# A change to a kernel

A Trainium2 kernel in raw Bass. Each change is traced through the code before it is run; then its result is given, and at the end why.

## The inputs

From the reference program:

~~~python
D_MODEL = 1024
BATCH = 1
SEQ = 512
DEPTH = 1
CHUNK = 64
N_LEFT_CHUNKS = 8
BAND = (N_LEFT_CHUNKS + 1) * CHUNK
A_HEADS = 8
A_HEAD_DIM = 64
A_WIDTH = A_HEADS * A_HEAD_DIM
REL_CLIP = 256
B_HEADS = 8
B_HEAD_DIM = 64
B_WIDTH = B_HEADS * B_HEAD_DIM
IDX_HEADS = 8
IDX_DIM = 32
TOPK_MAX = 256
Q_BLOCK = 128
ROPE_THETA = 500000.0
ROT_DIM_B = B_HEAD_DIM // 4
ROT_DIM_IDX = IDX_DIM // 4
EPS = 1e-6
NEG = -1e30
SPLIT_SIZES = (
    A_WIDTH, A_WIDTH, A_WIDTH, A_WIDTH,
    B_WIDTH, B_HEAD_DIM, B_HEAD_DIM, B_WIDTH,
    IDX_HEADS * IDX_DIM, IDX_DIM, IDX_HEADS,
    D_MODEL, D_MODEL,
)
IN_WIDTH = sum(SPLIT_SIZES)
DEPTH_2 = 2
N_MIXERS = 2
N_A_LAYERS = (DEPTH_2 + 1) // 2
N_B_LAYERS = DEPTH_2 // 2
HG_HEADS = 6
HG_KDIM = 128
HG_VDIM = 128
HG_CHUNK = 64
HG_F = HG_HEADS * HG_KDIM
HG_V = HG_HEADS * HG_VDIM
MLA_HEADS = 6
MLA_Q_LORA = 384
MLA_KV_LORA = 256
MLA_NOPE = 128
MLA_ROPE = 64
MLA_QK = MLA_NOPE + MLA_ROPE
MLA_VDIM = 128
ROPE_THETA_2 = 10000.0
MIX_W = 768
def setup_inputs(seed=0):
    out = dict(first_inputs(seed))
    for name, value in second_inputs(seed + 1).items():
        if name != "x":
            out[name + "_2"] = value
    return out
def setup_inputs(seed=0):
    import zlib
    import numpy as np
    out = dict(_drawn_inputs(seed))
    spreads = {}
    factors = {'norm_gain': 3.452,
     'b_merge': 8.0,
     'rel_bias': 5.569,
     'mix_norm_g_2': 3.402,
     'ffn_norm_g_2': 2.84,
     'mem_norm_g_2': 8.0,
     'mem_q_norm_g_2': 8.0,
     'mem_k_norm_g_2': 8.0,
     'conv_b_2': 2.913,
     'hg_lb_logits_2': 2.902,
     'hg_out_norm_g_2': 4.622,
     'mla_qa_norm_g_2': 8.0,
     'mla_kva_norm_g_2': 8.0,
     'mla_q_norm_g_2': 8.0,
     'mla_k_norm_g_2': 8.0}
    for name, (base, spread) in spreads.items():
        noise = np.random.default_rng([zlib.crc32(name.encode()), seed]).standard_normal(out[name].shape)
        drawn = base * np.exp(spread * noise) if base else spread * noise
        out[name] = __import__('jax').numpy.asarray(drawn.astype(out[name].dtype))
    for name, factor in factors.items():
        out[name] = (out[name] * factor).astype(out[name].dtype)
    return out
~~~

## The kernel

This version passes the check below. Parts that the changes do not touch are left out, as marked.

~~~python
import itertools
from contextlib import ExitStack
import numpy as np
import concourse.bass as bass
from concourse import mybir
F32 = mybir.dt.float32
F32R = mybir.dt.float32r
I32 = mybir.dt.int32
I8 = mybir.dt.int8
ALU = mybir.AluOpType
ACT = mybir.ActivationFunctionType
P = 128
# ... lines 13 to 25 left out
IDXD = 32
# ... lines 27 to 44 left out
class Job:
    def __init__(self, slabs, banks, kts, empties):
        self.slabs, self.banks, self.kts, self.empties = slabs, banks, kts, empties
        self.done = slabs[-1] + 1
    def bank(self, t=0):
        return PLACE[self.banks[t]]
def plan_stream():
    jobs, emptied, place, before, n, u, at_ = {}, [], [], [], 0, 0, 0
# ... lines 53 to 67 left out
    for k in ("vbiw", "iq0", "iq1", "ikb"):
# ... lines 69 to 134 left out
JOBS, EMPTIED, PLACE, BEFORE, NSLAB = plan_stream()
# ... lines 136 to 174 left out
def build(nc, stream, xt_in, memt_in, pars, convp, consts, rope_tabs, toep, masks8, resets, cz_in, pos_in, out):
    with ExitStack() as ctx:
# ... lines 177 to 182 left out
        def sem(name):
            return ctx.enter_context(nc.semaphore(name))
# ... lines 185 to 215 left out
        IQ = at("IQ", [P, 2, TOK], A0 + 48)
        IK = at("IK", [P, TOK], A0 + 52)
        COSI = at("COSI", [P, TOK], A0 + 54)
        SINI = at("SINI", [P, TOK], A0 + 56)
# ... lines 220 to 227 left out
        IQT = at("IQT", [P, 2, TOK], A0 + 79)
# ... lines 229 to 283 left out
        HALF = [slice(0, DH), slice(DH, P)]
        def keys_and_queries(h, m):
            return bass.AP(tensor=HKQ[:, h, :].tensor, offset=TOK * h,
                           ap=[[2 * HG * TOK, P], [2 * m, TOK // (2 * m)], [HG * TOK + m, 2], [1, m]])
        DBS = ctx.enter_context(nc.psum_tensor("DB", [P, 4, TOK], F32))
        SC = [bank(f"SC{i}") for i in range(2)]
        TB = bank("TB")
        OB = bank("OB")
        DB = [DBS[:, i, :] for i in range(4)] + [TB[:, :]]
        RH = [RS, SB[:, 1, :]]
        LOGIT = (SC[0], SC[1], TB, OB)
        RELU = (SB[:, 0, :], SB[:, 1, :], PB[:, 0, :], PB[:, 1, :])
        SUMS_AT = {"mk": (SC[0], 0), "qm0": (SC[0], 16), "hoa": (TB, 16), "hob": (TB, 32), "hoc": (TB, 40),
                   "qm1": (OB, 12), "qn": (SC[0], 28), "kn": (SC[0], 52)}
        KN0 = HEADS["kn0"][1][0]
        def square_at(idx):
            if idx < KN0:
                return SQ[:, idx % 2, :]
            return (SQ[:, 0, :], SQ[:, 1, :], PB[:, 0, :], PB[:, 1, :])[(idx - KN0) % 4]
        GAIN2 = LBC[:, 8:16]
        GAINQK = LBC[:, 1:2]
        GAINM = [LBC[:, 2 + l:3 + l] for l in range(2)]
        def memory(k):
            return MRAW[k // 4][:, k % 4, :]
        def flat(t):
            return t if len(t.shape) == 2 else t.rearrange("p o n -> p (o n)")
        def col(name, i=0):
            c = COLS[name][0] + i
            return PAR[:, c:c + 1]
        raw_in = [sem(f"raw_in{i}") for i in range(RING)]
        hi_done = sem("hi_done")
        lo_done = sem("lo_done")
        hi_half = sem("hi_half")
        lo_half = sem("lo_half")
        slab_used = sem("slab_used")
        act_emptied = sem("act_emptied")
        dve_emptied = sem("dve_emptied")
        consts_in = sem("consts_in")
        pars_in = sem("pars_in")
        zeros_set = sem("zeros_set")
        col_ready = sem("col_ready")
        xscaled = sem("xscaled")
        tabs_in = sem("tabs_in")
        one_set = sem("one_set")
        x_in = [sem(f"x_in{k}") for k in range(KD)]
        mem_in = sem("mem_in")
        toep_in = [sem(f"toep_in{i}") for i in range(2)]
        hg_in = sem("hg_in")
        pos_ready = sem("pos_ready")
        sq_done = sem("sq_done")
        ss_done = sem("ss_done")
        std_done = sem("std_done")
        rs_ready = sem("rs_ready")
        rs_spread = sem("rs_spread")
        hs_bc = sem("hs_bc")
        kn_root = sem("kn_root")
        hs_rb = sem("hs_rb")
        kpe_sq = sem("kpe_sq")
        kpe_ss = sem("kpe_ss")
        kn_sum = sem("kn_sum")
        kn_std = sem("kn_std")
        lat_sq = sem("lat_sq")
        lat_acc = sem("lat_acc")
        lat_ss = sem("lat_ss")
        kv_var = sem("kv_var")
        kv_std = sem("kv_std")
        kv_bc = sem("kv_bc")
        kv_spread = sem("kv_spread")
        qm_sum = sem("qm_sum")
        qn_sum = sem("qn_sum")
        vb_turned = sem("vb_turned")
        acc_done = sem("acc_done")
        xh_done = sem("xh_done")
        xl_done = sem("xl_done")
        rscaled = sem("rscaled")
        root_sq = sem("root_sq")
        sum_made = sem("sum_made")
        x_back = sem("x_back")
        squared = sem("squared")
        scaled = sem("scaled")
# ... lines 364 to 370 stand in the diff
        roped = sem("roped")
        ilog_done = sem("ilog_done")
        irelu_done = sem("irelu_done")
        iacc_done = sem("iacc_done")
        qk_done = sem("qk_done")
        bm_done = sem("bm_done")
        exp_done = sem("exp_done")
        score_read = sem("score_read")
        o_high = sem("o_high")
        sums_done = sem("sums_done")
        nrm_done = sem("nrm_done")
        tr_done = sem("tr_done")
        pt_done = sem("pt_done")
        pv_done = sem("pv_done")
        o_out = sem("o_out")
        zb_used = sem("zb_used")
        za_gate = sem("za_gate")
        hs_sq = sem("hs_sq")
        hs_ss = sem("hs_ss")
        hs_std = sem("hs_std")
        hs_done = sem("hs_done")
        lb_e = sem("lb_e")
        lb_done = sem("lb_done")
        hf_ln = sem("hf_ln")
        lv_e = sem("lv_e")
        lv_x = sem("lv_x")
        lv_w = sem("lv_w")
        lv_mm = sem("lv_mm")
        lv_cp = sem("lv_cp")
        decays_ready = sem("decays_ready")
        ho_mm = sem("ho_mm")
        ho_out = sem("ho_out")
        cv_i = sem("cv_i")
        cv_c = sem("cv_c")
        cv_s = sem("cv_s")
        g_done = sem("g_done")
        ang_done = sem("ang_done")
        sin_done = sem("sin_done")
        sin_neg = sem("sin_neg")
        dve_chain = sem("dve_chain")
        act_chain = sem("act_chain")
        arena_free = sem("arena_free")
        gain_done = sem("gain_done")
        cv_g = sem("cv_g")
        hg_tanh = sem("hg_tanh")
        out_made = sem("out_made")
        yh_made = sem("yh_made")
        reset_ready = sem("reset_ready")
        out_done = sem("out_done")
        OUT2 = (OB, DB[3])
        EX = (DB[2], DB[3])
        HOUT = (OB[:, :], OB[:, :], DB[0], SC[0][:, :], SC[1][:, :], OB[:, :])
        MOUT = ((OB, OB), (TB, TB))
        SCORE = {"ab": (SC[0], SC[1]), "m0": (SC[0], SC[1]),
                 "lm": (SC[0], SC[1])}
        SHIFT = (SB[:, 0, :], SB[:, 1, :], SQ[:, 0, :], SQ[:, 1, :])
        PROB = (PB[:, 0, :], PB[:, 1, :], PB[:, 2, :], RS[:, :])
        GROUP0 = {"a": 0, "b": 4, "m0": 8, "l": 10, "m1": 10}
        def flipped(s):
            if s["kind"] == "m0":
                return TB[:, :].rearrange("p (e w) -> p e w", e=2), PT[:, 0, :].rearrange("p (e w) -> p e w", e=2)
            return DBS[:, 0:2, 0:s["w"]], PT[:, :, 0:s["w"]]
        def steps_a():
            for p in range(4):
                for i in range(NT):
                    for e in range(2):
                        r = slice(DH * e, DH * e + DH)
                        w = P * (i + 1)
                        h = 2 * p + e
                        yield dict(qk=[(QA[r, p, P * i:P * i + P], KA[r, p, 0:w])], w=w,
                                   bias=TP[:, p % 2, e, TOK - w:TOK],
                                   v=[VA[:, s, DH * h:DH * h + DH] for s in range(i + 1)],
                                   bank=OUT2[p % 2], o=OUT2[p % 2][r, P * i:P * i + P], first=(i == 0 and e == 0), last=(i == NT - 1 and e == 1),
                                   kind="a", grp=p)
        def steps_b():
            for p in range(4):
                for i in range(NT):
                    for e in range(2):
                        r = slice(DH * e, DH * e + DH)
                        w = P * (i + 1)
                        off = {1: 0, 2: 256, 3: 640}.get(i, 0)
                        yield dict(qk=[(QB[r, p, P * i:P * i + P], KBT[r, 0:w])], w=w,
                                   bias=CHB if i == 0 else MB[:, off:off + w],
                                   v=[VB[:, s, :] for s in range(i + 1)],
                                   bank=OUT2[p % 2], o=OUT2[p % 2][r, P * i:P * i + P], first=(i == 0 and e == 0), last=(i == NT - 1 and e == 1),
                                   kind="b", grp=p)
        def steps_m(l):
            q = QM if l == 0 else QM1
            for p in range(2):
                for i in range(NT):
                    for e in range(2):
                        r = slice(DH * e, DH * e + DH)
                        h = 2 * p + e
                        c = 8 * p + 2 * i + e
                        yield dict(rq=RQM[:, c:c + 1], both=RQM[:, c - e:c - e + 2], qk=[(q[r, p, P * i:P * i + P], MKT[l][r, p, :])], w=MEM,
                                   bias=CZ[:, 0:MEM],
                                   v=[MVT[l][:, s, DH * h:DH * h + DH] for s in range(2)],
                                   bank=MOUT[l][p], o=MOUT[l][p][r, P * i:P * i + P], first=(i == 0 and e == 0), last=(i == NT - 1 and e == 1),
                                   kind=f"m{l}", grp=p)
        def steps_l():
            for j in range(0, MLH, 2):
                for i in range(NT):
                    for e in range(2):
                        h, r = j + e, HALF[e]
                        w = P * (i + 1)
                        c = 8 * (h // 2) + 2 * i + h % 2
                        yield dict(rq=HR[:, GROUPS["qn"][0] % 2, c, :],
                                   both=HR[:, GROUPS["qn"][0] % 2, c - e:c - e + 2, 0], qk=[(QN[:, h, P * i:P * i + P], KN[:, h, 0:w]),
                                       (QR[r, h // 2, P * i:P * i + P], KR[r, h // 2, 0:w])], w=w,
                                   bias=CZ[:, TOK - w:TOK],
                                   v=[MV[:, s, P * h:P * h + P] for s in range(i + 1)],
                                   bank=OUT2[e], o=OUT2[e][:, P * i:P * i + P], first=(i == 0), last=(i == NT - 1),
                                   kind="l", grp=h)
        def steps_lm():
            latent, memory_ = list(steps_l()), list(steps_m(1))
            yield from memory_[0:4]
            for j in range(3):
                yield from latent[8 * j:8 * j + 6]
                yield from memory_[4 * j + 4:4 * j + 6]
                yield from latent[8 * j + 6:8 * j + 8]
                yield from memory_[4 * j + 6:4 * j + 8]
        segments, g = {}, 0
        for name, it in (("ab", list(steps_a()) + list(steps_b())), ("m0", list(steps_m(0))),
                         ("lm", list(steps_lm()))):
            for s in it:
                s["g"], s["group"] = g, GROUP0[s["kind"]] + s["grp"]
                s["score"] = SCORE[name][g % 2]
                if s["kind"] == "m1":
                    s["score"] = DB[2][:, MEM * (g % 2):MEM * (g % 2) + MEM]
                earlier = [r["g"] for r in it if r.get("g", g) < g - g % 2 and (name != "lm" or r["kind"] == s["kind"])]
                s["scored"] = max(earlier, default=-1) + 1
                g += 1
            two, first_group = name == "ab", it[0]["group"]
            for s in it:
                if name == "lm":
                    s["left"] = {3: 12, 5: 15}.get(s["grp"], 0) if s["kind"] == "l" else 13 * s["grp"]
                else:
                    s["left"] = s["group"] - (two and s["group"] > first_group)
            segments[name] = list(zip(it[0::2], it[1::2]))
        SCALED0 = segments["m0"][0][0]["g"]
        block = ctx.enter_context(nc.Block())
        @block.sync
        def _(sp):
            sp.dma_start(RAW[:, 0, :], stream[0]).then_inc(raw_in[0], 16)
            for k in range(0, KD, 2):
                sp.dma_start(X[:, k, :], xt_in[k]).then_inc(x_in[k], 16)
                if k == 4:
                    sp.dma_start(RAW[:, 1, :], stream[1]).then_inc(raw_in[1], 16)
            sp.dma_start(CONST[:, :, :], consts).then_inc(consts_in, 16)
            for j in range(2, RING):
                sp.dma_start(RAW[:, j, :], stream[j]).then_inc(raw_in[j], 16)
            for i, t in enumerate((COSI, SINI, COSB, SINB)):
                sp.dma_start(t[:, :], rope_tabs[i]).then_inc(tabs_in, 16)
            sp.dma_start(CZ[:, :], cz_in).then_inc(tabs_in, 16)
            sp.dma_start(CW[:, :, :, :], convp).then_inc(tabs_in, 16)
            def turn_halves(dst, src, at_, head, half, signal):
                for h in range(P // head):
                    a = at_(h)
                    sp.dma_start(dst[head * h:head * h + half], src[a + half:a + 2 * half]).then_inc(signal, 16)
                    sp.dma_start(dst[head * h + half:head * h + 2 * half], src[a:a + half]).then_inc(signal, 16)
# ... lines 531 to 538 stand in the diff
                    turn_halves(KBTT, KBT, lambda h: 0, DH, 8, kb_turned)
                sp.wait_ge(lo_done, n - RING + 1)
                sp.dma_start(RAW[:, n % RING, :], stream[n]).then_inc(raw_in[n % RING], 16)
            with sp.Fori(4, NSLAB // RING) as it:
                for j in range(RING):
                    sp.wait_ge(lo_done, it * RING + (j - RING + 1))
                    sp.dma_start(RAW[:, j, :], stream[bass.ds(it * RING + j, 1)].rearrange("o p n -> (o p) n")
                                 ).then_inc(raw_in[j], 16)
            for n in range(NSLAB // RING * RING, NSLAB):
                sp.wait_ge(lo_done, n - RING + 1)
                sp.dma_start(RAW[:, n % RING, :], stream[n]).then_inc(raw_in[n % RING], 16)
            for m in range(KD):
                sp.wait_ge(dve_emptied, EMPTIED[JOBS[f"dn1{m}"].banks[0]][1])
                sp.dma_start(out[m], X[:, m, :]).then_inc(out_done, 16)
            sp.wait_ge(out_done, 16 * KD)
        @block.gpsimd
        def _(pool):
            def low(j, n):
                s = j % SPLIT
                pool.wait_ge(hi_done, n + 1)
                nc.gpsimd.tensor_tensor(WL[:, s, :], RAW[:, j, :], WH[:, s, :].bitcast(F32),
                                        ALU.subtract).then_inc(lo_done, 1)
            def lows(first, end):
                a, b = -(-first // RING), end // RING
                for n in range(first, a * RING):
                    low(n % RING, n)
                with pool.Fori(a, b) as it:
                    for j in range(RING):
                        low(j, it * RING + j)
                for n in range(b * RING, end):
                    low(n % RING, n)
            def low_in_halves(n):
                a, b = slice(0, SLAB // 2), slice(SLAB // 2, SLAB)
                pool.wait_ge(hi_half, HALVED.index(n) + 1)
                nc.gpsimd.tensor_tensor(WL[:, n % SPLIT, a], RAW[:, n % RING, a], WH[:, n % SPLIT, a].bitcast(F32),
                                        ALU.subtract).then_inc(lo_half, 1)
                pool.wait_ge(hi_done, n + 1)
                nc.gpsimd.tensor_tensor(WL[:, n % SPLIT, b], RAW[:, n % RING, b], WH[:, n % SPLIT, b].bitcast(F32),
                                        ALU.subtract).then_inc(lo_done, 1)
            s0 = JOBS["hg0"].slabs[0]
            nc.gpsimd.memset(QBT[:, :, :], 0.0).then_inc(turn_clear, 1)
            low(0, 0)
            low_in_halves(1)
            lows(2, JOBS["za7"].done + SPLIT)
            lows(JOBS["za7"].done + SPLIT, HALVED[1])
            for n in HALVED[1:-1]:
                low_in_halves(n)
            lows(HALVED[-2] + 1, s0 + 1)
            pool.wait_ge(decays_ready, 1)
            pool.wait_ge(exp_done, segments["m0"][-1][1]["g"] + 1)
            for h in range(HG):
                b = HB[:, h, :]
                for l in range(8):
                    e = SB[:, l % 2, :]
                    if l >= 2:
                        pool.wait_ge(lv_x, 9 * h + l - 1)
                    elif h:
                        pool.wait_ge(lv_x, 9 * h - 2 * (l == 0))
                    if l < 7:
                        m = LEVELS[l]
                        bv = b.rearrange("p (n s m) -> p n s m", s=2, m=m)
                        ev = e.rearrange("p (n s m) -> p n s m", s=2, m=m)
                        ref = bv[:, :, 0, m - 1:m].broadcast_to([P, TOK // (2 * m), m])
                        nc.gpsimd.tensor_tensor(ev[:, :, 1, :], bv[:, :, 1, :], ref, ALU.subtract)
                        nc.gpsimd.tensor_tensor(ev[:, :, 0, :], ref, bv[:, :, 0, :], ALU.subtract).then_inc(lv_e, 1)
                    else:
                        bv = b.rearrange("p (n m) -> p n m", m=P)
                        nc.gpsimd.tensor_tensor(e.rearrange("p (n m) -> p n m", m=P),
                                                bv[:, :, P - 1:P].broadcast_to([P, NT, P]), bv, ALU.subtract).then_inc(lv_e, 1)
                    if h and l == 7:
                        low((s0 + h + 1) % RING, s0 + h + 1)
                    if h == 1 and l == 1:
                        pool.wait_ge(lv_w, 10)
                        low((s0 + 1) % RING, s0 + 1)
            n = JOBS["wo02"].slabs[0]
            low((n - 1) % RING, n - 1)
            low_in_halves(n)
            lows(n + 1, JOBS["uv1"].done + SPLIT)
            lows(JOBS["uv1"].done + SPLIT, NSLAB)
        @block.tensor
        def _(pe):
            mm = nc.tensor.matmul
            def wait_empty(u):
                if BEFORE[u] is not None:
                    who, c = EMPTIED[BEFORE[u]]
                    pe.wait_ge(act_emptied if who == "act" else dve_emptied, c)
# ... lines 625 to 627 left out
            def feature_tiles(name, hi, lo, n=TOK, xready=None, inputs=None):
                job = JOBS[name]
                u = job.banks[0]
# ... lines 631 to 652 left out
            def packed_tiles(name, operands):
# ... lines 654 to 657 left out
                for a, (hi, lo) in enumerate(operands):
                    wait_empty(job.banks[a])
# ... lines 660 to 672 left out
            def token_tiles(name, hi, lo, n, tiles=NT, xready=None):
                job = JOBS[name]
                per = job.kts // len(job.slabs)
                for j, sl in enumerate(job.slabs):
                    s = sl % SPLIT
                    for kk in range(per):
# ... lines 679 to 685 left out
                        for t in range(tiles):
                            if k == 0:
                                wait_empty(job.banks[t])
# ... lines 689 to 772 left out
            def emptied(name, by=act_emptied):
                return by, EMPTIED[JOBS[name].banks[-1]][1]
# ... lines 775 to 807 left out
            for k, _ in enumerate(feature_tiles("iq1", xh, xl)):
# ... lines 809 to 823 left out
            for i in range(1, NT):
                for four in range(IDXH // 4):
                    if n:
                        pe.wait_ge(irelu_done, n)
                    for h in range(4):
                        r = slice(IDXD * h, IDXD * h + IDXD)
                        mm(LOGIT[h][:, 0:P * (i + 1)], IQ[r, four, P * i:P * i + P], IK[r, 0:P * (i + 1)],
# ... lines 831 to 986 left out
            def tail(l, hi, lo, ni, inputs, jobs=range(KD)):
# ... lines 988 to 997 left out
                s0, u0 = ja.slabs[0], ja.banks[0]
                d0 = EMPTIED[u0 - 4][1]
# ... lines 1000 to 1012 left out
                s0, u0 = jd.slabs[0], jd.banks[0]
                d0 = EMPTIED[BEFORE[u0]][1]
# ... lines 1015 to 1108 left out
        def _(act):
# ... lines 1110 to 1131 left out
            def evac(name, dst, func=ACT.Copy, t=0, width=TOK, **kw):
                job_ready(name)
                A(dst, DB[JOBS[name].bank(t)][:, 0:width], func, **kw).then_inc(act_emptied, 1)
# ... lines 1135 to 1223 left out
            A(SQ[0:72, 1, :], DB[JOBS["vbiw"].bank()][0:72, :], ACT.Copy).then_inc(act_emptied, 1)
            norm_std(0)
            evac("iq0", IQ[:, 0, :])
# ... lines 1227 to 1235 left out
            evac("iq1", IQ[:, 1, :])
            job_ready("ikb")
            both = DB[JOBS["ikb"].bank()]
            for a in range(P // IDXD):
                A(IK[IDXD * a:IDXD * a + IDXD, :], both[DH:DH + IDXD, :], ACT.Copy).then_inc(ik_copied, 1)
            for half in HALF:
                last = A(KBT[half, :], both[0:DH, :], ACT.Copy)
            last.then_inc(act_emptied, 1)
# ... lines 1244 to 1265 left out
            for t in range(NT):
                A(VA[:, t, :], DB[JOBS["va"].bank(t)][:, :], ACT.Identity, scale=NR[:, t, :]).then_inc(act_emptied, 1)
# ... lines 1268 to 1272 left out
            act.wait_ge(act_emptied, EMPTIED[JOBS["qb3"].banks[0]][1])
# ... lines 1274 to 1292 left out
            act.wait_ge(act_emptied, EMPTIED[JOBS["za7"].banks[0]][1])
# ... lines 1294 to 1320 left out
            def memory_values(l):
                job_ready(f"mv{l}")
                for t in range(2):
                    A(MVT[l][:, t, :], DB[JOBS[f"mv{l}"].bank(t)][:, 0:MEM], ACT.Identity, scale=ST[:, 28 + t:29 + t]
                      ).then_inc(act_emptied, 1)
            def memory_squares(l):
                for k in range(2):
                    act.wait_ge(dve_emptied, EMPTIED[JOBS[f"mk{l}{k}"].banks[0]][1])
# ... lines 1329 to 1343 left out
            act.wait_ge(act_emptied, EMPTIED[JOBS["qm01"].banks[0]][1])
            for k in range(2):
                head_square(HEADS[f"qm0{k}"][1][0], QM[:, k, :])
            for k in range(HG):
# ... lines 1348 to 1354 left out
                A(HK[:, k, :], b[:, :], ACT.Sigmoid, scale=-1.0).then_inc(act_emptied, 1)
            for k in range(HG):
                act.wait_ge(act_emptied, EMPTIED[JOBS[f"hf{k}"].banks[0]][1])
                A(HB[:, k, :], HB[:, k, :], ACT.Ln, scale=LBC[:, 30 + k:31 + k], bias=LBC[:, 24 + k:25 + k]).then_inc(hf_ln, 1)
            for k in range(HG):
                split_past(f"hq{k}")
                act.wait_ge(rscaled, HG + k + 1)
                A(HQ[:, k, :], DB[JOBS[f"hq{k}"].bank()], ACT.Silu).then_inc(act_emptied, 1)
            def values(k, tiles=range(NT)):
                for t in tiles:
                    A(HV[:, t, 384 * k:384 * k + 384], DB[JOBS[f"hv{k}"].bank(t)][:, 0:384], ACT.Identity,
                      scale=ST[:, 24 + t:25 + t]).then_inc(act_emptied, 1)
# ... lines 1367 to 1385 left out
            act.wait_ge(act_emptied, EMPTIED[JOBS["hv1"].banks[1]][1])
# ... lines 1387 to 1440 left out
            def tail(l, ni):
# ... lines 1442 to 1446 left out
                s0, u0, base = ja.slabs[0], ja.banks[0], FF * l
                with act.Fori(0, FF // 2) as it:
                    for jj in range(2):
# ... lines 1450 to 1458 left out
                        act.wait_ge(dve_emptied, it * 4 + (EMPTIED[u0 + 2 * jj][1]))
# ... lines 1460 to 1475 left out
            def evacuated(name, t=0):
                act.wait_ge(act_emptied, EMPTIED[JOBS[name].banks[t]][1])
# ... lines 1478 to 1514 left out
            for k in range(3):
# ... lines 1516 to 1518 left out
                A(QR[:, k, :], b[:, :], ACT.Identity, scale=col("qn", 1)).then_inc(act_emptied, 1)
# ... lines 1520 to 1536 left out
            def head_values(k):
                act.wait_ge(slab_used, JOBS[f"uv{k}"].done)
                for t in range(NT):
                    A(MV[:, t, 384 * k:384 * k + 384], DB[JOBS[f"uv{k}"].bank(t)][:, 0:384], ACT.Identity,
                      scale=VSCALE[:, t:t + 1]).then_inc(act_emptied, 1)
# ... lines 1542 to 1554 left out
        def _(dve):
# ... lines 1556 to 1587 left out
            def rope(r, x, cos, sin, turned, ready):
                dve.wait_ge(*ready)
                if r:
                    dve.wait_ge(roped, r)
                link(V.tensor_tensor(TMP[:, 0, :], turned, sin, ALU.mult))
                link(V.tensor_tensor(x, x, cos, ALU.mult))
                V.tensor_tensor(x, x, TMP[:, 0, :], ALU.add).then_inc(roped, 1)
# ... lines 1595 to 1647 left out
                        dve.wait_ge(exp_done, g + 1)
                        V.reciprocal(ST[:, 16 + g % 4:17 + g % 4], ST[:, 8 + g % 4:9 + g % 4]).then_inc(sums_done, 1)
                    for s in pair:
                        g, p = s["g"], PROB[s["g"] % 4][:, 0:s["w"]]
                        dve.wait_ge(sums_done, g + 1)
                        V.tensor_scalar(p, p, ST[:, 16 + g % 4:17 + g % 4], None, ALU.mult).then_inc(nrm_done, 1)
                for k in range(n + 4):
                    for _ in range(4 if beside is not None and k >= 2 else 0):
                        next(beside, None)
                    if 2 <= k < n + 2:
                        normalise(seg[k - 2])
                    if k < n:
                        for s in seg[k]:
                            g = s["g"]
                            if s["kind"] == "a" and s["first"]:
                                dve.wait_ge(toep_in[s["grp"] % 2], 16 * (1 + s["grp"] // 2))
                            dve.wait_ge(qk_done, seg[k][1]["g"] + 1 if s["kind"] == "m1" else g + 1)
                            if g >= 4:
                                dve.wait_ge(exp_done, g - 3)
                            least = ST[:, g % 4:g % 4 + 1]
                            last = V.tensor_tensor_reduce(out=SHIFT[g % 4][:, 0:s["w"]], in0=s["score"][:, 0:s["w"]], in1=s["bias"],
                                                          scale=-1.0, scalar=3.0e38, op0=ALU.add, op1=ALU.min, accum_out=least)
                            last.then_inc(score_read if "rq" in s else bm_done, 1)
                        if "rq" in s:
                            dve.wait_ge(score_read, s["g"] + 1 - SCALED0)
                            least = ST[:, s["g"] % 4 - 1:s["g"] % 4 + 1]
                            V.scalar_tensor_tensor(least, least, -1.0, s["both"], ALU.mult, ALU.mult).then_inc(bm_done, 2)
                    if between is not None and k <= n:
                        between(k)
                    if k >= 4:
                        leaving += [group_out(s) for s in seg[k - 4] if s["last"]]
                    if keep and k == n + 3:
                        break
                    while leaving and seg[0][0]["kind"][0] == "m" and next(leaving[0], "left") != "left":
                        pass
                    for _ in range(6 if seg[0][0]["kind"] == "l" else 2):
                        if leaving and next(leaving[0], "left") == "left":
                            leaving.pop(0)
                for group in () if keep else leaving:
                    for _ in group:
                        pass
                dve.wait_ge(tr_done, seg[-1][0]["g"] // 2 + 1)
                return itertools.chain(*leaving)
            V.memset(ST[:, 31:32], 1.0).then_inc(one_set, 1)
            V.memset(PT[:, 0, :], 0.0).then_inc(zeros_set, 1)
            V.memset(IQT[:, :, :], 0.0)
            V.memset(IKT[:, :], 0.0)
            V.memset(KBTT[:, :], 0.0).then_inc(turn_clear, 1)
            dve.wait_ge(pars_in, 16)
            for k in range(KD):
                dve.wait_ge(x_in[k], 16)
                dve.wait_ge(xh_done, k + 1)
                V.scalar_tensor_tensor(XL[:, k, :], X[:, k, :], col("norm_gain", k), XH[:, k, :].bitcast(F32), ALU.mult,
                                       ALU.subtract).then_inc(xl_done, 1)
            for k in range(1, KD):
                add_square(0, k)
            dve.wait_ge(std_done, 1)
            norm_root(0)
            c0 = COLS["lb"][0]
            lg = [PAR[:, c0 + HG * j:c0 + HG * j + HG] for j in range(3)]
            mx, lb, om = LBC[:, 18:24], LBC[:, 24:30], LBC[:, 30:36]
            link(V.tensor_tensor(mx, lg[0], lg[1], ALU.max))
            link(V.tensor_tensor(mx, mx, lg[2], ALU.max))
            for j in range(2):
                link(V.tensor_tensor(LBC[:, 6 * j:6 * j + 6], lg[j], mx, ALU.subtract))
            V.tensor_tensor(LBC[:, 12:18], lg[2], mx, ALU.subtract).then_inc(lb_e, 1)
            link(V.tensor_copy(ROOT0[:, :], SC[1][:, :]))
            V.tensor_scalar(ST[:, 20:24], NR[:, :, 0], float(IDXH ** -0.5 * IDXD ** -0.5), None, ALU.mult).then_inc(col_ready, 1)
            dve.wait_ge(lb_e, 2)
            link(V.tensor_tensor(mx, LBC[:, 0:6], LBC[:, 6:12], ALU.add))
            link(V.tensor_tensor(mx, mx, LBC[:, 12:18], ALU.add))
            link(V.reciprocal(mx, mx))
            link(V.tensor_tensor(lb, LBC[:, 0:6], mx, ALU.mult))
            link(V.tensor_scalar(om, lb, -1.0, 1.0, ALU.mult, ALU.add))
            c1, c2 = COLS["final_gain"][0], COLS["mix0"][0]
            link(V.tensor_tensor(GAINQK, col("qn"), col("kn"), ALU.mult))
            for l in range(2):
                link(V.tensor_tensor(GAINM[l], col(f"mq{l}"), col(f"mk{l}"), ALU.mult))
            link(V.tensor_tensor(GAIN2, PAR[:, c1:c1 + KD], PAR[:, c2:c2 + KD], ALU.mult))
            V.tensor_scalar(mx, om, float(P ** -0.5), None, ALU.mult).then_inc(lb_done, 1)
# ... lines 1728 to 1735 stand in the diff
            for table in (COSB, SINB):
                link(V.tensor_tensor(table[:, :], table[:, :], ROOT0[:, :], ALU.mult))
            rope(3, KBT[:, :], COSB[:, :], SINB[:, :], KBTT[:, :], (kb_turned, 16 * 4))
            first_out("qa1", QA[:, 1, :], DH ** -0.5)
            n, off = 0, 0
            for i in range(1, NT):
                w = P * (i + 1)
                sc = MB[:, off:off + w]
                for h in range(IDXH):
                    dve.wait_ge(irelu_done, n + 1)
                    wt = IW[:, i, h:h + 1]
                    if h == 0:
                        V.tensor_scalar(sc, RELU[n % 4][:, 0:w], wt, None, ALU.mult).then_inc(iacc_done, 1)
                    else:
                        dve.wait_ge(iacc_done, n)
                        V.scalar_tensor_tensor(sc, RELU[n % 4][:, 0:w], wt, sc, ALU.mult, ALU.add).then_inc(iacc_done, 1)
                    n += 1
                    if n in (4, 8):
                        first_out(f"qa{n // 4 + 1}", QA[:, n // 4 + 1, :], DH ** -0.5)
                    elif n % 4 == 0:
                        first_out(f"ka{n // 4 - 3}", KA[:, n // 4 - 3, :])
                off += w
            dve.wait_ge(iacc_done, n)
            def selection():
                off = 0
                for i in range(1, NT):
                    w = P * (i + 1)
                    sc = MB[:, off:off + w]
                    link(V.memset(MB[0:CHUNK, off + w - CHUNK:off + w], BARRED))
                    for _ in range(TOPK // 8):
                        link(V.max(MX8[:, :], sc))
                        link(V.match_replace(sc, MX8[:, :], sc, TAKEN))
                        yield
                    link(V.tensor_scalar(sc, sc, 0.5 * (TAKEN + BARRED), NEG, ALU.is_gt, ALU.mult))
                    off += w
            chosen = selection()
            for _ in range(40):
                next(chosen)
            for k in range(8):
                first_scaled(SCALED[k])
                if 2 <= k < 6:
                    rope(2 + k, QB[:, k - 2, :], COSB[:, :], SINB[:, :], QBT[:, k - 2, :], (qb_turned, 16 * 4))
                for _ in range(3 if k < 2 else KD if k == 6 else 0):
                    next(chosen, None)
            def gates_scaled(k):
                if k and k % 4 == 0:
                    first_scaled(f"za{k // 4 - 1}")
            attention(segments["ab"], between=gates_scaled)
            dve.wait_ge(o_out, 8)
            for k in range(KD):
                first_scaled(f"zb{k}")
                j = JOBS[f"pab{k}"]
                dve.wait_ge(slab_used, j.done)
                dve.wait_ge(za_gate, k + 1)
                V.tensor_tensor(TMP[:, 0, :], DB[j.bank()][:, :], ZA[:, k, :], ALU.mult).then_inc(dve_emptied, 1)
                dve.wait_ge(act_emptied, EMPTIED[JOBS[f"zb{k}"].banks[0]][1])
                V.tensor_tensor(TMP[:, 1, :], DB[j.bank(1)][:, :], SQ[:, k % 2, :], ALU.mult).then_inc(dve_emptied, 1)
                dve.wait_ge(dve_emptied, EMPTIED[j.banks[1]][1])
                link(V.tensor_tensor(TMP[:, 0, :], TMP[:, 0, :], TMP[:, 1, :], ALU.add))
                split_out(MH[:, k, :], ML[:, k, :], TMP[:, 0, :], zb_used)
                dve.wait_ge(zb_used, k + 1)
                if k:
                    add_square(1, k, MEM)
            link(V.memset(TB[:, :], 0.0))
            link(V.memset(OB[:, :], 0.0))
            for k in range(KD):
                j = JOBS[f"o1_{k}"]
                dve.wait_ge(slab_used, j.done)
                V.tensor_tensor(DB[j.bank()], DB[j.bank()], X[:, k, :], ALU.add).then_inc(sum_made, 1)
                for a in range(3 * k, min(3 * k + 3, 2 * KD)):
                    l, t = a // KD, a % KD
                    c = slice(MEM * l, MEM * l + MEM)
                    dve.wait_ge(xh_done, XLB[1] + a + 1)
                    V.scalar_tensor_tensor(MXL[:, t, c], memory(t), col(f"mem{l}", t), MXH[:, t, c].bitcast(F32), ALU.mult,
                                           ALU.subtract).then_inc(xl_done, 1)
                late_low(LATE[2] + k, k, j.bank(), GAIN2[:, k:k + 1], ((TB, SQ), (OB, PB)))
                if k == 0:
                    dve.wait_ge(std_done, 2)
                    link(V.reciprocal(NR[:, 0:2, :], NR[:, 0:2, :]))
                    link(V.tensor_copy(ST[:, 28:30], NR[:, 0:2, 0]))
# ... lines 1816 to 1899 left out
            def output_made(h, bank_):
                dve.wait_ge(hs_rb, spread_of(f"ho{h}") + 1)
                link(V.scalar_tensor_tensor(bank_, HQ[:, h, :], LBC[:, 0:1], bank_, ALU.mult, ALU.mult))
                dve.wait_ge(dve_emptied, EMPTIED[JOBS[f"hg{h}"].banks[0]][1])
                V.tensor_tensor(bank_, bank_, HGT[:, h, :], ALU.mult).then_inc(out_made, 1)
            def output_gated(h):
                dve.wait_ge(hs_sq, HEADS[f"ho{h}"][1][0] + 1)
                dve.wait_ge(dve_emptied, EMPTIED[JOBS[f"hg{h}"].banks[0]][1])
# ... lines 1908 to 2006 left out
            def tail(l, ni, gain):
# ... lines 2008 to 2019 left out
                s0, u0, base, c0 = ja.slabs[0], ja.banks[0], FF * l, chain[0]
                d0 = EMPTIED[u0][1]
# ... lines 2022 to 2048 left out
                s0, u0 = jd.slabs[0], jd.banks[0]
# ... lines 2050 to 2112 left out
            dve.wait_ge(dve_emptied, EMPTIED[JOBS["kpe"].banks[0]][1])
# ... lines 2114 to 2116 left out
            rope(8, KPR[:, :], COSM[:, :], SINM[:, :], TB[:, :], (rot_done, 1))
# ... lines 2118 to 2125 left out
            rope(9, QR[:, 0, :], COSM[:, :], SINM[:, :], TB[:, :], (rot_done, 2))
# ... lines 2127 to 2131 left out
            rope(10, QR[:, 1, :], COSM[:, :], SINM[:, :], TB[:, :], (rot_done, 3))
            keys(0, 1)
            rope(11, QR[:, 2, :], COSM[:, :], SINM[:, :], TB[:, :], (rot_done, 4))
# ... lines 2135 to 2147 left out
def host_layout(inputs):
# ... lines 2149 to 2152 left out
    qa, ka, va, ga, qb, kb, vb, gb, iq, ik, iw, za, zb = (w_in[:, o[i]:o[i + 1]] for i in range(13))
# ... lines 2154 to 2173 left out
    feature("iq0", c(iq, 0))
    feature("iq1", c(iq, 1))
    feature("ikb", np.concatenate([kb, ik, np.zeros((D, P - DH - IDXD), np.float32)], 1))
# ... lines 2177 to 2254 left out
    consts = np.stack([np.eye(P, dtype=np.float32), np.ones((P, P), np.float32),
                       (part // DH == free // DH).astype(np.float32), rotation(DH, 16, 1.0), rotation(IDXD, 8, 1.0),
# ... lines 2257 to 2267 left out
    rope_tabs = np.stack([*rope_table(IDXD, 8), *rope_table(DH, 16)])
# ... lines 2269 to 2279 left out
    return dict(stream=stream, xt=xt, memt=memt, pars=pars, convp=convp, consts=consts, rope=rope_tabs,
# ... lines 2281 to 2295 left out
~~~

## The check

Each version is built for the chip and then run in the instruction-level simulator with its race detector on. The run must end, and the outputs must be finite and agree with the reference within bounds. A version can fail by a data race, a semaphore race, a deadlock, NaN or inf, wrong values, a read of memory that it has not written, or a refusal by the build. The simulator fills memory that was never written with NaN and refuses most reads of bytes that still belong to an earlier tile. The race detector takes semaphore waits and drains, with what follows from them, as order. Queue order serves between TensorE's matmuls and transposes, except in the row-tile case below; on another engine it does not order a compute instruction's write after an earlier compute instruction's read, whatever the distance. It also counts as data races, when nothing orders them, two engines on one PSUM bank and 32-partition quadrant, reads included; two matmuls from different row tiles of one tiling mode into one bank and quadrant; and two Pool instructions in which different Q7 cores both read or both write the same 16 partitions, the cores being counted from each operand's start partition. A wait on an engine's compute instruction covers its earlier compute instructions. Most reads of SBUF or PSUM bytes last written under another tensor's name are refused, padding included.

## Change 1, to the kernel above

~~~diff
--- before.py
+++ after.py
@@ -364,7 +364,7 @@
         rot_done = sem("rot_done")
         turn_clear = sem("turn_clear")
         qb_turned = sem("qb_turned")
-        iq_turned = sem("iq_turned")
+        iq_turned = [sem(f"iq_turned{k}") for k in range(2)]
         ik_turned = sem("ik_turned")
         kb_turned = sem("kb_turned")
         ik_copied = sem("ik_copied")
@@ -531,8 +531,10 @@
             for n in range(RING, 4 * RING):
                 if n == 7:
                     sp.wait_ge(turn_clear, 2)
-                    sp.wait_ge(act_emptied, EMPTIED[JOBS["iq1"].banks[0]][1])
-                    turn_halves(IQT, IQ, lambda h: IDXD * h, IDXD, 4, iq_turned)
+                    for k in range(2):
+                        sp.wait_ge(act_emptied, EMPTIED[JOBS[f"iq{k}"].banks[0]][1])
+                        turn_halves(IQT[:, k, :], IQ[:, k, :], lambda h: IDXD * h, IDXD, 4, iq_turned[k])
+                if n == 8:
                     sp.wait_ge(ik_copied, 1)
                     turn_halves(IKT, IK, lambda h: 0, IDXD, 4, ik_turned)
                     sp.wait_ge(act_emptied, EMPTIED[JOBS["ikb"].banks[0]][1])
@@ -1728,8 +1730,8 @@
             dve.wait_ge(tabs_in, 16 * 6)
             for table in (COSI, SINI):
                 link(V.tensor_tensor(table[:, :], table[:, :], ROOT0[:, :], ALU.mult))
-            rope(0, IQ[:, 0, :], COSI[:, :], SINI[:, :], IQT[:, 0, :], (iq_turned, 16 * 8))
-            rope(1, IQ[:, 1, :], COSI[:, :], SINI[:, :], IQT[:, 1, :], (iq_turned, 16 * 8))
+            rope(0, IQ[:, 0, :], COSI[:, :], SINI[:, :], IQT[:, 0, :], (iq_turned[0], 16 * 8))
+            rope(1, IQ[:, 1, :], COSI[:, :], SINI[:, :], IQT[:, 1, :], (iq_turned[1], 16 * 8))
             first_out("qa0", QA[:, 0, :], DH ** -0.5)
             dve.wait_ge(ik_copied, P // IDXD)
             rope(2, IK[:, :], COSI[:, :], SINI[:, :], IKT[:, :], (ik_turned, 16 * 8))
~~~

### Trace

**1. The diff, hunk by hunk.**
- Semaphores: `iq_turned` becomes a list of two, `iq_turned0` and `iq_turned1`.
- Sync queue, `n == 7`: the turn of IQ into IQT splits by the middle index `k`. Each half waits for `act_emptied` of `iq{k}` and signals `iq_turned[k]`.
- Sync queue, `n == 8`: the IKT and KBTT turns move here, past the load of slab 7.
- Vector queue: `rope(0, ...)` waits on `iq_turned[0]` and `rope(1, ...)` on `iq_turned[1]`, both for `16 * 8`.

**2. Counts.** `turn_halves` runs `for h in range(P // head)`: with `head` 32, h = 0..3, two DMAs each, so 8 DMAs and 8 × 16 = 128 per call. Before, one call with a [4, 2, 512] piece gave 128. Now each `k` gives 128 on its own semaphore, and 16 * 8 = 128. Can rope 0 be met by DMAs of the second half? They increment a different semaphore, so 128 on `iq_turned[0]` means exactly its eight DMAs have landed. The Trainium skill on DMA says only the full increment means all data landed; the full total is what is awaited.

**3. Addresses.** For k = 1, h = 3: `a` = 96, destination rows 96:100 from source rows 100:104, then 100:104 from 96:100, in `IQT[:, 1, :]` and `IQ[:, 1, :]`. Over k these are the same elements as the old three-dimensional pieces. The sliced operands are two-dimensional, [4, 512], partition dimension first with unit step: legal for a plain SBUF copy issued from SP. The lambda `IDXD * h` does not capture `k`, so no late binding arises.

**4. Is IQ written before it is read by the DMA?** ACT runs `evac("iq0", IQ[:, 0, :])`, which increments `act_emptied`, and later `evac("iq1", IQ[:, 1, :])`. SP waits for the `iq0` count before reading half 0 and for `iq1` before half 1. While half 0 is being turned, ACT may write half 1: disjoint bytes. IQT itself is cleared by `V.memset(IQT[:, :, :], 0.0)`; `turn_clear` reaches 2 only after Pool's QBT memset and the later KBTT memset on Vector, and a wait on an engine's compute instruction covers its earlier compute instructions. That also supplies the rows rope reads but no DMA writes.

**5. Can rope 0 write under a live DMA?** `rope` writes `x` = `IQ[:, 0, :]` after its eight readers finished. The half-1 DMAs can still be in flight, but read only `IQ[:, 1, :]` and write `IQT[:, 1, :]`. Rope 1 waits for those by `iq_turned[1]`, and for `roped` 1 before it reuses `TMP[:, 0, :]`. Rope 0 may start sooner than before; TMP's earlier users outside Vector are not printed, and the tables are fixed by linked operations.

**6. Does `n == 8` occur?** The loop is `range(RING, 4 * RING)`. The value of RING is left out. It must be at most 7 for `n == 7` to have worked, and 8 is included for any RING of 3 or more. The loads `for j in range(2, RING)` would be empty at RING 2, so 8 is taken as reached.

**7. Could the later IKT and KBTT turns deadlock?** New order on SP: half turns, `lo_done` ≥ 8 − RING, slab 7, then `ik_copied`, IKT, `ikb` emptied, KBTT, `lo_done` ≥ 9 − RING, slab 8. The old code held slab 7 until `ikb` was emptied, so `ikb` uses slabs up to 6, all loaded earlier. The extra requirement ahead of IKT is the low part of slab 7 − RING, for instance slab 3 if RING is 4. Pool's `low` waits only on `hi_done`. Vector does rope 0, rope 1, `first_out("qa0")`, then waits for `ik_turned`; the low part of so early a slab has no printed dependency on that wait. The hi split itself is in left-out lines.

**8. Ordering lost by the move.** The n = 8 block lacks its own `turn_clear` wait, but SP already passed it at n = 7. Rope 2 still waits for `ik_turned` 128, and rope 3 for `kb_turned` 64 (two heads, four DMAs). Slab 7 now loads without waiting for `ikb`; its slot is protected by `lo_done`, whose Pool instruction follows the hi part through `hi_done`.

**9. Names and budget.** One extra semaphore stays below the 256 on the core, of which some are reserved, on the printed list. Any use of `iq_turned` in left-out lines cannot be checked.

**10. Weighing.** No fault was met. The riskiest new access is rope 0 overwriting `IQ[:, 0, :]` while half 1 is still turning; `(iq_turned[0], 16 * 8)` closes it, with disjoint halves. The forecast is a pass, with the remaining doubt in unprinted RING and hi-split lines.

Verdict before the run: it passes the check (chance of passing: 90 in 100).

### Result

The version passed the check.

## Why change 1 passed

A near version failed with a semaphore race:

~~~text
SemaphoreRace: DVE (I-9455) waits for semaphore $165 iq_turned >= 128, which can be met by SP (I-172) (incremented it to 16), SP (I-173) (incremented it to 32), SP (I-174) (incremented it to 48), SP (I-175) (incremented it to 64), SP (I-176) (incremented it to 80), SP (I-177) (incremented it to 96), SP (I-178) (incremented it to 112), SP (I-179) (incremented it to 128) and also by SP (I-173) (incremented it to 32), SP (I-174) (incremented it to 48), SP (I-175) (incremented it to 64), SP (I-176) (incremented it to 80), SP (I-177) (incremented it to 96), SP (I-178) (incremented it to 112), SP (I-179) (incremented it to 128), SP (I-181) (incremented it to 144): on hardware the wait may pass aft [cut]
~~~

From that version to this one:

~~~diff
--- before.py
+++ after.py
@@ -365,5 +365,5 @@
         turn_clear = sem("turn_clear")
         qb_turned = sem("qb_turned")
-        iq_turned = sem("iq_turned")
+        iq_turned = [sem(f"iq_turned{k}") for k in range(2)]
         ik_turned = sem("ik_turned")
         kb_turned = sem("kb_turned")
@@ -534,5 +534,5 @@
                     for k in range(2):
                         sp.wait_ge(act_emptied, EMPTIED[JOBS[f"iq{k}"].banks[0]][1])
-                        turn_halves(IQT[:, k, :], IQ[:, k, :], lambda h: IDXD * h, IDXD, 4, iq_turned)
+                        turn_halves(IQT[:, k, :], IQ[:, k, :], lambda h: IDXD * h, IDXD, 4, iq_turned[k])
                 if n == 8:
                     sp.wait_ge(ik_copied, 1)
@@ -1731,6 +1731,6 @@
             for table in (COSI, SINI):
                 link(V.tensor_tensor(table[:, :], table[:, :], ROOT0[:, :], ALU.mult))
-            rope(0, IQ[:, 0, :], COSI[:, :], SINI[:, :], IQT[:, 0, :], (iq_turned, 16 * 8))
-            rope(1, IQ[:, 1, :], COSI[:, :], SINI[:, :], IQT[:, 1, :], (iq_turned, 16 * 16))
+            rope(0, IQ[:, 0, :], COSI[:, :], SINI[:, :], IQT[:, 0, :], (iq_turned[0], 16 * 8))
+            rope(1, IQ[:, 1, :], COSI[:, :], SINI[:, :], IQT[:, 1, :], (iq_turned[1], 16 * 8))
             first_out("qa0", QA[:, 0, :], DH ** -0.5)
             dve.wait_ge(ik_copied, P // IDXD)
~~~

The place most easily broken is `rope(0, ...)`, which starts while the second half of the turn may still be in flight. It reads `IQT[:, 0, :]` and overwrites `IQ[:, 0, :]`, so exactly the eight DMAs of half 0 must have landed. `(iq_turned[0], 16 * 8)` awaits them: only four heads times two DMAs, 16 each, increment that semaphore, so 128 is its full total. Half 1 signals `iq_turned[1]` and touches only the other middle index.

The near version gave both halves one `iq_turned` and waited for 128, then `16 * 16`. Its message names the wait for 128: I-172 to I-179 meet it, and so do I-173 to I-179 with I-181, eight increments of 16 that leave out I-172. I-181 is likely the first DMA of half 1. Rope 0 could then start with a DMA of half 0 unfinished.

The rule comes from the message, and the Trainium skill on DMA agrees: DMAs in flight on one semaphore can fill each other's count. The passing kernel had one batch of eight DMAs on `iq_turned`, and both ropes waited for all 128.

On a chip. No chip run of this version is shown, and a pass in the simulator leaves that open.

The trace in hindsight. Step 2 decided it: half 1's DMAs increment a different semaphore, so 128 on `iq_turned[0]` means exactly its eight DMAs. Step 5 completed it with the disjoint halves. The recount agrees: 8 DMAs and 128 per half, 4 DMAs and 64 for KBTT, `lo_done` at 8 − RING and 9 − RING for slabs 7 and 8.

Steps 6 and 7 rested on the unprinted RING and on left-out hi-split lines, step 5 on unprinted earlier users of TMP, and step 9 on unseen uses of `iq_turned`. The pass settles these for the simulator: the moved IKT and KBTT turns neither vanish nor deadlock, and no stale use of the old name stops the build.

To carry over. When one batch of DMAs is split so that a consumer may start after the first part, check that the partial wait's semaphore is incremented by that part alone, or that every other increment of it is ordered after the wait or after the increments that the wait counts; a threshold below the total of DMAs in flight together on one semaphore does not say which have landed.
